# A change to a kernel

A Trainium2 kernel in raw Bass. Each change is traced through the code before it is run; then its result is given, and at the end why.

## The inputs

From the reference program:

~~~python
D_MODEL = 1024
BATCH = 1
SEQ = 128
DEPTH = 2
DEC_BATCH = 1
DEC_SEQ = 512
PAST_LEN = 128
GRID_W = 64
HEAD_DIM = 64
N_RET_HEADS = 8
N_NA_HEADS = 8
RET_WIDTH = N_RET_HEADS * HEAD_DIM
NA_WIDTH = N_NA_HEADS * HEAD_DIM
MIX_WIDTH = RET_WIDTH + NA_WIDTH
IN_WIDTH = 4 * RET_WIDTH + 3 * NA_WIDTH
D_FF = 2816
CONV_W = 3
CHUNK = 128
NA_KH_MAX = 8
NA_KW = 16
NA_QB = 16
NA_KB = 2 * NA_KW
ATTN_QBLOCK = 128
ROPE_BASE = 10000.0
EPS = 1e-6
NEG_INF = -1e9
kernel_name = "hymba_retention_natten_prefix_dit"
_drawn_inputs = setup_inputs
def setup_inputs(seed: int = 0) -> dict:
    key = jax.random.key(seed)
    ks = jax.random.split(key, 24)
    f32 = jnp.float32
    def nrm(k, shape, scale):
        return scale * jax.random.normal(k, shape, f32)
    decay_base = jnp.log(jnp.power(2.0, 5.0 + jnp.arange(N_RET_HEADS, dtype=f32)) - 1.0)
    return {
        'x_prompt': nrm(ks[0], (BATCH, SEQ, D_MODEL), 1.0),
        'x_sample': nrm(ks[1], (DEC_BATCH, DEC_SEQ, D_MODEL), 1.0),
        'c': nrm(ks[2], (DEC_BATCH, D_MODEL), 1.0),
        'cache_na_k': nrm(ks[3], (DEC_BATCH, DEPTH, PAST_LEN, N_NA_HEADS, HEAD_DIM), 1.0),
        'cache_na_v': nrm(ks[4], (DEC_BATCH, DEPTH, PAST_LEN, N_NA_HEADS, HEAD_DIM), 1.0),
        'state_ret_fwd': nrm(ks[5], (DEC_BATCH, DEPTH, N_RET_HEADS, HEAD_DIM, HEAD_DIM), 0.5),
        'state_ret_bwd': nrm(ks[6], (DEC_BATCH, DEPTH, N_RET_HEADS, HEAD_DIM, HEAD_DIM), 0.5),
        'c_ctx': nrm(ks[7], (D_MODEL,), 1.0),
        'ada_w': nrm(ks[8], (DEPTH, D_MODEL, 6 * D_MODEL), 0.5 * D_MODEL ** -0.5),
        'ada_b': nrm(ks[9], (DEPTH, 6 * D_MODEL), 0.02),
        'g_pre_mix': 1.0 + nrm(ks[10], (DEPTH, D_MODEL), 0.05),
        'g_post_mix': 1.0 + nrm(ks[11], (DEPTH, D_MODEL), 0.05),
        'g_pre_ffn': 1.0 + nrm(ks[12], (DEPTH, D_MODEL), 0.05),
        'g_post_ffn': 1.0 + nrm(ks[13], (DEPTH, D_MODEL), 0.05),
        'w_in': nrm(ks[14], (DEPTH, D_MODEL, IN_WIDTH), D_MODEL ** -0.5),
        'ret_decay_fwd': decay_base + nrm(ks[15], (DEPTH, N_RET_HEADS), 0.1),
        'ret_decay_bwd': decay_base + nrm(ks[16], (DEPTH, N_RET_HEADS), 0.1),
        'na_rpb': nrm(ks[17], (DEPTH, N_NA_HEADS, 2 * NA_KH_MAX - 1, 2 * NA_KW - 1), 0.5),
        'w_out': nrm(ks[18], (DEPTH, MIX_WIDTH, D_MODEL), MIX_WIDTH ** -0.5),
        'w_up': nrm(ks[19], (DEPTH, D_MODEL, 2 * D_FF), D_MODEL ** -0.5),
        'conv_w': nrm(ks[20], (DEPTH, CONV_W, 2 * D_FF), CONV_W ** -0.5),
        'conv_b': nrm(ks[21], (DEPTH, 2 * D_FF), 0.02),
        'w_down': nrm(ks[22], (DEPTH, D_FF, D_MODEL), D_FF ** -0.5),
    }
def setup_inputs(seed=0):
    import zlib
    import numpy as np
    out = dict(_drawn_inputs(seed))
    spreads = {}
    factors = {'state_ret_fwd': 8.0, 'state_ret_bwd': 8.0, 'conv_b': 5.187}
    for name, (base, spread) in spreads.items():
        noise = np.random.default_rng([zlib.crc32(name.encode()), seed]).standard_normal(out[name].shape)
        drawn = base * np.exp(spread * noise) if base else spread * noise
        out[name] = jnp.asarray(drawn.astype(out[name].dtype))
    for name, factor in factors.items():
        out[name] = (out[name] * factor).astype(out[name].dtype)
    return out
~~~

## The kernel

This version passes the check below. Parts that the changes do not touch are left out, as marked.

~~~python
from contextlib import ExitStack
import numpy as np
import concourse.bass as bass
# ... lines 4 to 10 stand in the diff
P = 128
D = 1024
DEPTH = 2
CTX = 128
LAT = 512
TOK = CTX + LAT
NT = TOK // P
# ... lines 18 to 20 left out
DH = 64
H = 8
HP = H // 2
# ... lines 24 to 26 left out
W = 512
# ... lines 28 to 31 left out
BIG = 3.0e38
# ... lines 33 to 39 stand in the diff
G_IN = NB_IN * 4
# ... lines 41 to 83 left out
def build(nc, t):
    with ExitStack() as ctx:
        def sem(name):
            return ctx.enter_context(nc.semaphore(name))
        def sb(name, shape, dt=F32, stack=ctx):
            return stack.enter_context(nc.sbuf_tensor(name, shape, dt))
        x = sb("x", [P, NT, D])
        raw = sb("raw", [P, SLOTS, 1024])
        w_hi = sb("w_hi", [P, SLOTS, 1024], F32R)
# ... lines 93 to 100 stand in the diff
        ada_sq = sb("ada_sq", [P, D])
        par = sb("par", [P, NPAR])
        mod = sb("mod", [P, ADA, 2])
# ... lines 104 to 111 stand in the diff
        ctx_v = sb("ctx_v", [P, H, DH])
# ... lines 113 to 118 left out
        gn = sb("gn", [P, 4, NT, H])
# ... lines 120 to 127 left out
        with ExitStack() as s:
            y_ffn = sb("y_ffn", [P, NT, W], F32, s)
            zt_ffn = sb("zt_ffn", [P, D], F32, s)
        aT_lo = sb("aT_lo", [P, KD, TOK], F32R)
# ... lines 132 to 161 stand in the diff
            diag = sb("diag", [P, NT, P], F32, s)
            tf = sb("tf", [P, 2, TOK], F32, s)
            y_mix = sb("y_mix", [P, NT, W], F32, s)
# ... lines 165 to 172 left out
        bank = [ctx.enter_context(nc.psum_tensor(f"bank{i}", [P, 512], F32)) for i in range(8)]
        CTX_BANK = (4, 7)
        PER, PRIME, LEAD = {}, {}, {}
        def counted(name, per, prime=0, lead=0):
            s_ = sem(name)
            PER[s_], PRIME[s_], LEAD[s_] = per, prime, lead
            return s_
# ... lines 180 to 188 left out
        par_in = counted("par_in", 16 * 6)
        bias_in = counted("bias_in", 16)
# ... lines 191 to 197 stand in the diff
        pre_std = counted("pre_std", 2 * NT)
# ... lines 199 to 206 left out
        rope_done = counted("rope_done", 2 * NT)
# ... lines 208 to 230 stand in the diff
        bias_done = counted("bias_done", NBIAS)
# ... lines 232 to 267 left out
        def at(s_, layer, n):
            return layer * PER[s_] + (n + PRIME[s_] + LEAD[s_])
# ... lines 270 to 279 left out
        halves = [(DH * (h % 2), h // 2) for h in range(H)]
# ... lines 281 to 284 left out
        qk_blocks = [0, 1, 5, 6]
# ... lines 286 to 292 stand in the diff
            sp_.dma_start(cond[:].rearrange("p c d -> p (c d)"), t["cond"].to_broadcast([P, 2 * D])).then_inc(cond_in, 16)
            sp_.wait_ge(primed, 1)
            def stream(layer, first, last):
                with sp_.Fori(first, last) as r:
# ... lines 297 to 307 left out
            with sp_.Fori(0, DEPTH) as layer:
                lay = bass.ds(layer, 1)
                for dst, src in [(par[:], t["par"][lay].rearrange("o p n -> p (o n)")),
# ... lines 311 to 314 left out
                                 (ctx_v[:, :, 0:DH], t["ctx_v"][lay].rearrange("o p h d -> (o p) h d"))]:
                    sp_.dma_start(dst, src).then_inc(par_in, 16)
                stream(layer, 0, BIAS_ROUND)
                sp_.dma_start(bias_raw[:], t["bias"][lay].rearrange("o p n -> p (o n)")).then_inc(bias_in, 16)
# ... lines 319 to 324 stand in the diff
                    tt, p0 = 1 + r // 2, GRID_W * (r % 2)
                    for jb in range(NQB):
                        sp_.dma_start(vt[CB * r:CB * (r + 1), 1 + jb, :, 0:DH],
# ... lines 328 to 330 left out
                sp_.wait_ge(in_copied, at(in_copied, layer, 4 * NT + 1))
                sp_.dma_start(t["nk"][lay].rearrange("o p n -> (o p) n"), tm[:, 0, :]).then_inc(kv_out, 16)
                stream(layer, BIAS_ROUND + 4, ROUNDS)
            for tt in range(NT):
                sp_.wait_ge(x_done, DEPTH * 2 * NT + NT + tt + 1)
                dst = t["yp"] if tt == 0 else t["ys"][(tt - 1) * P:tt * P, :]
# ... lines 337 to 348 stand in the diff
                        bias[:, :, e_, :].rearrange("p h (r c) -> p h r c", c=CB),
# ... lines 350 to 357 stand in the diff
            return w_used, at(w_used, layer, 4 * b + 4)
# ... lines 359 to 377 left out
        def blk(ap):
            return ap.rearrange("p (a q) -> p a q", a=4)
# ... lines 380 to 384 left out
        def _(act):
# ... lines 386 to 394 left out
            def pre_norm(w, layer):
                for tt in range(NT):
# ... lines 397 to 400 left out
                    act.activation(std[:, tt:tt + 1], ssq[:, 0, tt:tt + 1], ACT.Sqrt, bias=eps[:],
                                   scale=1.0 / D).then_inc(pre_std, 1)
# ... lines 403 to 405 left out
                for k in range(KD):
                    i = KD * w + k
                    act.wait_ge(norm_mod, at(norm_mod, layer, i + 1))
# ... lines 409 to 429 stand in the diff
                if b == 6:
                    act.wait_ge(v_moved, at(v_moved, layer, PER[v_moved]))
                    act.wait_ge(kv_out, at(kv_out, layer, 32))
                for tt in range(NT):
                    act.wait_ge(qk_tp, at(qk_tp, layer, NT * qk_blocks.index(b) + tt + 1))
# ... lines 435 to 449 left out
            def half_squares(w, n, layer):
                for tt in range(NT):
# ... lines 452 to 457 left out
                    if n == 1:
                        act.wait_ge(y_base, at(y_base, layer, w + 1))
                        act.activation(std[:, tt:tt + 1], ssq[:, 1, tt:tt + 1], ACT.Sqrt, bias=base[:, tt:tt + 1],
                                       scale=1.0 / D).then_inc(post_std, 1)
            with act.Fori(0, DEPTH) as the_layer:
                layer = stage(act, the_layer)
                pre_norm(0, layer)
                act.wait_ge(lg_step, at(lg_step, layer, LG_ABS))
                act.activation(lgt[:, 2, :], lgt[:, 1, :], ACT.Exp, scale=-1.0).then_inc(lg_exp, 1)
                for b in range(NB_IN):
                    layer = stage(act, the_layer)
                    if b - 1 in qk_blocks:
                        qk_evac(b - 1, layer)
# ... lines 471 to 482 stand in the diff
                        act.wait_ge(*tile_done(b, tt, layer))
                        src = bank[in_bank(b, tt)][:]
                        if b == 3:
                            act.activation(sg[:, tt, :], src, ACT.Silu).then_inc(in_copied, 1)
                            continue
                        if b == 2:
                            act.activation(vt[:, tt, :, 0:DH], src.rearrange("p (h d) -> p h d", h=H),
                                           ACT.Copy).then_inc(in_copied, 1)
                        else:
                            act.activation((vn if b == 4 else tm)[:, tt, :], src, ACT.Copy).then_inc(in_copied, 1)
# ... lines 493 to 516 stand in the diff
                layer = stage(act, the_layer)
                for tt in range(NT):
                    act.wait_ge(mix_tp, at(mix_tp, layer, tt + 1))
                    act.activation(aT_hi[:, 0:HP, tt * P:(tt + 1) * P], blk(bank[MIX_BANKS[tt]][:]),
                                   ACT.Copy).then_inc(mix_hi, 1)
# ... lines 522 to 591 left out
        def _(dve):
# ... lines 593 to 655 left out
            def decays(layer):
# ... lines 657 to 681 left out
                dve.scalar_tensor_tensor(T[3], T[3], 1.0, T[1], ALU.add, ALU.mult).then_inc(lg_step, 1)
                n += 1
                dve.tensor_scalar(T[2], lg_in, 0.0, None, ALU.min).then_inc(lg_step, 1)
                n += 1
                after()
                dve.scalar_tensor_tensor(lg[:].rearrange("p a h -> p (a h)"), T[3], -2.0, T[2], ALU.mult,
# ... lines 688 to 694 stand in the diff
                                    ).then_inc(lg_step, 1)
            def rotate(b, layer):
                for tt in range(NT):
                    ps_ = bank[in_bank(b, tt)]
                    dve.wait_ge(*tile_done(b, tt, layer))
# ... lines 700 to 707 stand in the diff
                    src = ps_[:].rearrange("p (h g e f) -> p h g e f", h=H, g=2, e=2)
                    swp = t1[:, 1, :].rearrange("p (h g e f) -> p h g e f", h=H, g=2, e=2)
                    sin = rope[:, 1, tt - 1, :].rearrange("p (g e f) -> p g e f", g=2, e=2)
                    if tt > 1:
                        dve.wait_ge(rope_done, at(rope_done, layer, NT * b + tt))
                    dve.tensor_tensor(t1[:, 0, :].rearrange("p (h d) -> p h d", h=H),
                                      ps_[:].rearrange("p (h d) -> p h d", h=H),
                                      rope[:, 0, tt - 1, :].unsqueeze(1).to_broadcast([P, H, DH]),
                                      ALU.mult).then_inc(rope_part, 1)
                    for e_ in range(2):
                        dve.tensor_tensor(swp[:, :, :, e_, :], src[:, :, :, 1 - e_, :],
                                          sin[:, :, e_, :].unsqueeze(1).to_broadcast([P, H, 2, 16]),
# ... lines 720 to 791 stand in the diff
# ... lines 792 to 821 left out
            with dve.Fori(0, DEPTH) as the_layer:
# ... lines 823 to 829 left out
                for b in range(NB_IN):
                    layer = stage(dve, the_layer)
                    col = ADA_FIRST + 4 * (b + 1)
# ... lines 833 to 835 left out
                    ada(col + 1, layer)
                    split_lo(4 * (b + 1) + 2, layer)
                    if b < 2:
# ... lines 839 to 848 stand in the diff
                        ada(col + 3, layer)
# ... lines 850 to 853 left out
                for tt in range(NT):
                    dve.wait_ge(mix_hi, at(mix_hi, layer, tt + 1))
                    dst = (slice(None), slice(0, HP), slice(tt * P, (tt + 1) * P))
# ... lines 857 to 861 left out
                for i in range(NU + 6):
# ... lines 863 to 887 left out
                    if 1 <= i <= NU:
                        u = i - 1
                        n = P * (1 + len(key_blocks(UNITS[u][0])[0]))
                        sum_, r_ = esum[:, u % 4, 0:1], 2 * u
# ... lines 892 to 959 left out
        def _(pe):
# ... lines 961 to 978 left out
            def qk_transposes(b, tts, layer):
# ... lines 980 to 984 left out
                for tt in tts:
# ... lines 986 to 991 left out
                    i_.then_inc(qk_tp, 1)
            def bank_free(b, tt, layer):
                if b == 0:
                    if tt == 4:
                        pe.wait_ge(norm_mod, at(norm_mod, layer, KD))
# ... lines 997 to 1005 stand in the diff
                        pe.wait_ge(gn_read, at(gn_read, layer, NT))
# ... lines 1007 to 1009 left out
                if tt < 2 and b - 2 in qk_blocks:
                    pe.wait_ge(qk_T, at(qk_T, layer, NT * qk_blocks.index(b - 2) + NT))
# ... lines 1012 to 1018 left out
            def in_granule(b, q, layer):
                g = 4 * b + q
                pe.wait_ge(*freed(stream_of(g), layer))
                for tt in range(NT):
                    if q == 0:
                        bank_free(b, tt, layer)
                    out, tok = bank[in_bank(b, tt)], slice(tt * P, (tt + 1) * P)
                    for kk in range(2):
# ... lines 1027 to 1029 left out
                        i_ = mm3(out[:], aT_hi[:, k, tok], aT_lo[:, k, tok],
                                 w_hi[:, g % 4, kk * W:(kk + 1) * W], w_lo[:, g % 4, kk * W:(kk + 1) * W],
                                 k == 0, k == KD - 1)
                    if tt == NT - 1:
# ... lines 1034 to 1090 stand in the diff
                part = slice(hs, hs + DH)
# ... lines 1092 to 1095 left out
                if jb == NQB:
                    pe.matmul(out[:, 0:P], qT[part, a, 0:P], kT[part, a, 0:P], start=True, stop=True).then_inc(na_s, 1)
# ... lines 1098 to 1115 left out
            def na_values(u, layer):
                jb, h = UNITS[u]
                keys, _ = key_blocks(jb)
                hs, a = halves[h]
# ... lines 1120 to 1138 left out
            with pe.Fori(0, DEPTH) as the_layer:
# ... lines 1140 to 1239 left out
                for n in range(2):
# ... lines 1241 to 1245 left out
                    def down_tile(i, tt):
                        for kk, kt in enumerate(DOWN_KT[i]):
                            q = kt % 4
                            tok = slice(tt * P, (tt + 1) * P)
# ... lines 1250 to 1273 left out
def constants():
# ... lines 1275 to 1279 left out
    for g, p in enumerate((pos // GRID_W, pos % GRID_W)):
        ang = p[:, None].astype(f) * inv[None, :]
        cos[:, g] = np.cos(ang)[:, None]
        sin[:, g, 0], sin[:, g, 1] = -np.sin(ang), np.sin(ang)
# ... lines 1284 to 1292 stand in the diff
    ok = np.stack([k < c + half,
                   k - CB >= c - half,
                   (k >= c - half) & (k < c + half),
# ... lines 1296 to 1302 stand in the diff
    f = np.float32
    a["xp"], a["xs"] = inp["x_prompt"][0], inp["x_sample"][0]
    a["cond"] = np.stack([inp["c_ctx"], inp["c"][0]]).reshape(1, 2 * D)
# ... lines 1306 to 1359 left out
~~~

## The check

Each version is built for the chip and then run in the instruction-level simulator with its race detector on. The run must end, and the outputs must be finite and agree with the reference within bounds. A version can fail by a data race, a semaphore race, a deadlock, NaN or inf, wrong values, a read of memory that it has not written, or a refusal by the build. The simulator fills memory that was never written with NaN and refuses most reads of bytes that still belong to an earlier tile. The race detector takes semaphore waits and drains, with what follows from them, as order. Queue order serves between TensorE's matmuls and transposes, except in the row-tile case below; on another engine it does not order a compute instruction's write after an earlier compute instruction's read, whatever the distance. It also counts as data races, when nothing orders them, two engines on one PSUM bank and 32-partition quadrant, reads included; two matmuls from different row tiles of one tiling mode into one bank and quadrant; and two Pool instructions in which different Q7 cores both read or both write the same 16 partitions, the cores being counted from each operand's start partition. A wait on an engine's compute instruction covers its earlier compute instructions. Most reads of SBUF or PSUM bytes last written under another tensor's name are refused, padding included.

## Change 1, to the kernel above

~~~diff
--- before.py
+++ after.py
@@ -4,7 +4,6 @@
 from concourse import mybir
 F32 = mybir.dt.float32
 F32R = mybir.dt.float32r
-F16 = mybir.dt.float16
 ACT = mybir.ActivationFunctionType
 ALU = mybir.AluOpType
 AX = mybir.AxisListType
@@ -33,7 +32,7 @@
 SCALE = DH ** -0.5
 CB = 16
 NQB = GRID_W // CB
-DIST = 7 * P
+NC = NT - 1
 SLOTS = 4
 ADA = 6 * KD
 ADA_FIRST = 2 * KD
@@ -93,8 +92,8 @@
         w_lo = sb("w_lo", [P, SLOTS, 1024], F32R)
         ident = sb("ident", [P, P])
         rope = sb("rope", [P, 2, NT - 1, DH])
-        dist = sb("dist", [P, DIST], F16)
-        qpos = sb("qpos", [P, 2, LAT], F16)
+        dist = sb("dist", [P, 2, P])
+        qpos = sb("qpos", [P, 2, P])
         kpos = sb("kpos", [P, 2])
         masks = sb("masks", [P, NBIAS, CB])
         cond = sb("cond", [P, 2, D])
@@ -104,8 +103,8 @@
         dec = sb("dec", [P, 2, H])
         lgt = sb("lgt", [P, 4, 2 * H])
         lg = sb("lg", [P, 2, H])
-        nlg = sb("nlg", [P, H])
         lgp = sb("lgp", [P, 2, HP])
+        cdec = sb("cdec", [P, 2, HP])
         kdec = sb("kdec", [P, 2, H])
         st0 = sb("st0", [P, 2, HP, DH])
         ctx_kT = sb("ctx_kT", [P, HP, P])
@@ -132,30 +131,26 @@
         with ExitStack() as s:
             qT = sb("qT", [P, HP, TOK], F32, s)
             with ExitStack() as s2:
-                xc = sb("xc", [P, NT, W], F32, s2)
-            with ExitStack() as s2:
                 vn = sb("vn", [P, NT, W], F32, s2)
             kT = sb("kT", [P, HP, TOK], F32, s)
             vt = sb("vt", [P, NT, H, DH], F32, s)
             sg = sb("sg", [P, NT, W], F32, s)
             with ExitStack() as s2:
-                xsq = sb("xsq", [P, NT, W], F32, s2)
-            with ExitStack() as s2:
                 t1 = sb("t1", [P, 2, W], F32, s2)
             with ExitStack() as s2:
-                toe = sb("toe", [P, 2, DIST], F32, s2)
-                qf = sb("qf", [P, 2, 2, LAT], F32, s2)
-                pr = sb("pr", [P, 4, LAT], F32, s2)
-                kp = sb("kp", [P, H, DH], F32, s2)
-                kd = sb("kd", [P, 2, H, DH], F32, s2)
+                dtab = sb("dtab", [P, 2, HP, P], F32, s2)
+                qexp = sb("qexp", [P, HP, 2, P], F32, s2)
+                qf = sb("qf", [P, 2, HP, 2, P], F32, s2)
+                pr = sb("pr", [P, 2, 2, HP, P], F32, s2)
+                sst = sb("sst", [P, NC - 1, 2, HP, DH], F32, s2)
+                kdc = sb("kdc", [P, H, DH], F32, s2)
             with ExitStack() as s2:
                 bias_raw = sb("bias_raw", [P, H * ROWS, 3 * CB], F32, s2)
                 bias = sb("bias", [P, H, NBIAS, P], F32, s2)
                 stt = sb("stt", [P, W], F32, s2)
                 with ExitStack() as s3:
-                    oT = sb("oT", [P, HP, TOK], F32, s3)
-                with ExitStack() as s3:
                     tm = sb("tm", [P, NT, W], F32, s3)
+                    kdf = sb("kdf", [P, 2, H, DH], F32, s3)
                 sp = sb("sp", [P, 4, W], F32, s2)
                 pt = sb("pt", [P, 2, W], F32, s2)
         with ExitStack() as s:
@@ -191,7 +186,7 @@
         kv_out = counted("kv_out", 16 * 3)
         v_moved = counted("v_moved", 16 * (1 + ROWS * NQB))
         mod_done = counted("mod_done", 5)
-        lg_step = counted("lg_step", 19)
+        lg_step = counted("lg_step", 18)
         lg_exp = counted("lg_exp", 1)
         kdec_done = counted("kdec_done", 1)
         pre_sq = counted("pre_sq", 2 * NT)
@@ -208,23 +203,23 @@
         in_copied = counted("in_copied", 5 * NT)
         qk_tp = counted("qk_tp", 4 * NT)
         qk_T = counted("qk_T", 4 * NT)
-        kp_done = counted("kp_done", 1)
-        kd_done = counted("kd_done", 1)
-        toe_lin = counted("toe_lin", H)
-        toe_min = counted("toe_min", H)
-        toe_exp = counted("toe_exp", H)
-        toe_done = counted("toe_done", H)
-        qf_exp = counted("qf_exp", HP)
-        qf_done = counted("qf_done", HP)
-        ret_s = counted("ret_s", 5 * H)
-        ret_p = counted("ret_p", 5 * H)
-        ret_av = counted("ret_av", 5 * H)
-        ret_oT = counted("ret_oT", HP + 1)
-        ret_tp = counted("ret_tp", NT)
+        kd_done = counted("kd_done", 8)
+        dt_lin = counted("dt_lin", 3)
+        dt_exp = counted("dt_exp", 1)
+        dt_done = counted("dt_done", 1)
+        qexp_done = counted("qexp_done", 1)
+        qf_done = counted("qf_done", NC)
+        inc_mm = counted("inc_mm", NC - 1)
+        sst_mul = counted("sst_mul", NC - 1)
+        sst_done = counted("sst_done", NC - 1)
+        ret_s = counted("ret_s", 2 * NT)
+        ret_p = counted("ret_p", 2 * NT)
+        ret_o = counted("ret_o", NT)
         st_mm = counted("st_mm", 1)
         st_done = counted("st_done", 1)
         gn_read = counted("gn_read", NT)
-        gn_step = counted("gn_step", 5 * NT)
+        gn_sum = counted("gn_sum", 4 * NT)
+        gn_step = counted("gn_step", 3 * NT)
         gn_sq = counted("gn_sq", NT)
         gn_std = counted("gn_std", NT)
         ret_done = counted("ret_done", NT)
@@ -286,7 +281,8 @@
         GB_BANKS = [5, 6, 7, 4]
         MIX_BANKS = [3, 4, 5, 6, 3]
         NA_BANKS = [0, 1, 2, 7]
-        RET_BANKS = [5, 6, 7, 2, 3]
+        RET_BANKS = [(6, 7), (4, 5)]
+        RET_OUT = [(2, 3), (0, 1)]
         out_bank = [[0, 1, 2, 3, 4], [5, 6, 7, 0, 1]]
         @block.sync
         def _(sp_):
@@ -319,6 +315,7 @@
                 sp_.wait_ge(st_done, at(st_done, layer, 1))
                 sp_.dma_start(t["st"][lay].rearrange("o p n -> (o p) n"), stt[:]).then_inc(kv_out, 16)
                 sp_.wait_ge(in_copied, at(in_copied, layer, 3 * NT))
+                sp_.wait_ge(ret_done, at(ret_done, layer, NT))
                 sp_.dma_start(t["nv"][lay].rearrange("o p n -> (o p) n"), vn[:, 0, :]).then_inc(kv_out, 16)
                 sp_.dma_start(vt[:, 0, :, 0:DH], vn[:, 0, :].rearrange("p (h d) -> p h d", h=H)).then_inc(v_moved, 16)
                 for r in range(ROWS):
@@ -337,12 +334,38 @@
                 sp_.dma_start(dst, x[:, tt, :]).then_inc(y_out, 16)
             sp_.wait_ge(y_out, 16 * NT)
             sp_.wait_ge(kv_out, 16 * 3 * DEPTH)
+        MOD_PRE, MOD_ALL = 2, 5
+        LG_ABS, LG_ALL = 2, 18
         @block.gpsimd
         def _(pool):
             for n, (s_, k) in enumerate((s_, k) for s_, k in PRIME.items() if k):
                 pool.memset(prime[:, n:n + 1], 0.0).then_inc(s_, k)
             pool.memset(eps[:], EPS).then_inc(primed, 1)
+            def exponents(dst, d):
+                return pool.tensor_tensor(
+                    dst, dist[:, d, :].unsqueeze(1).unsqueeze(1).to_broadcast([P, 2, HP, P]),
+                    lg[:, d, :].rearrange("p (i e) -> p e i", e=2).unsqueeze(3).to_broadcast([P, 2, HP, P]), ALU.mult)
             with pool.Fori(0, DEPTH) as layer:
+                pool.wait_ge(lg_step, at(lg_step, layer, LG_ALL))
+                exponents(dtab[:], 0).then_inc(dt_lin, 1)
+                exponents(pr[:, 0], 1).then_inc(dt_lin, 1)
+                pool.wait_ge(dt_lin, at(dt_lin, layer, 2))
+                pool.tensor_tensor(dtab[:], dtab[:], pr[:, 0], ALU.add).then_inc(dt_lin, 1)
+                def decayed(dst, tt, d):
+                    return pool.tensor_tensor(dst, tm[:, tt, :].rearrange("p (h d) -> p h d", h=H),
+                                              kdec[:, d, :].unsqueeze(2).to_broadcast([P, H, DH]), ALU.mult)
+                pool.wait_ge(kdec_done, at(kdec_done, layer, 1))
+                pool.wait_ge(rope_done, at(rope_done, layer, 2 * NT))
+                pool.wait_ge(qk_tp, at(qk_tp, layer, 2 * NT))
+                for dst, tt in ((kdc[:], 0), (kdf[:, 0], 2), (kdf[:, 1], 3)):
+                    decayed(dst, tt, 0).then_inc(kd_done, 1)
+                decayed(tm[:, 1, :].rearrange("p (h d) -> p h d", h=H), 1, 0).then_inc(kd_done, 1)
+                pool.wait_ge(kd_done, at(kd_done, layer, 3))
+                for tt in (4, 3, 2, 0):
+                    decayed(tm[:, tt, :].rearrange("p (h d) -> p h d", h=H), tt, 1).then_inc(kd_done, 1)
+                pool.wait_ge(dt_exp, at(dt_exp, layer, 1))
+                pool.tensor_tensor(dtab[:], dtab[:], ident[:].unsqueeze(1).unsqueeze(1).to_broadcast([P, 2, HP, P]),
+                                   ALU.add).then_inc(dt_done, 1)
                 pool.wait_ge(bias_in, at(bias_in, layer, 16))
                 for e_, part in enumerate([1, 0, 1, 2, 1]):
                     pool.tensor_tensor(
@@ -350,8 +373,6 @@
                         bias_raw[:].rearrange("p (h r) k -> p h r k", h=H)[:, :, :, part * CB:(part + 1) * CB],
                         masks[:, e_, :].unsqueeze(1).unsqueeze(1).to_broadcast([P, H, ROWS, CB]),
                         ALU.add).then_inc(bias_done, 1)
-        MOD_PRE, MOD_ALL = 2, 5
-        LG_ABS, LG_ALL = 2, 19
         def tile_done(b, tt, layer):
             if tt < NT - 1:
                 return in_done, at(in_done, layer, (NT - 1) * b + tt + 1)
@@ -409,21 +430,17 @@
                     act.activation(aT_hi[:, k, :], tf[:, k % 2, :], ACT.Copy).then_inc(norm_hi, 1)
                 for g in range(first + 2, first + 4):
                     split_hi(g, layer)
-            def toe_table(h, layer):
-                if h >= 2:
-                    act.wait_ge(ret_p, at(ret_p, layer, 5 * (h - 1)))
-                act.activation(toe[:, h % 2, :], dist[:], ACT.Copy, scale=lg[:, 0, h:h + 1]).then_inc(toe_lin, 1)
-                act.wait_ge(toe_min, at(toe_min, layer, h + 1))
-                act.activation(toe[:, h % 2, :], toe[:, h % 2, :], ACT.Exp).then_inc(toe_exp, 1)
-            def query_decay(a, layer):
-                if a >= 2:
-                    act.wait_ge(ret_av, at(ret_av, layer, 10 * (a - 1)))
-                act.activation(qf[:, a % 2, 0, :], qpos[:, 0, :], ACT.Exp, scale=lgp[:, 0, a:a + 1])
-                act.activation(qf[:, a % 2, 1, :], qpos[:, 1, :], ACT.Exp,
-                               scale=lgp[:, 1, a:a + 1]).then_inc(qf_exp, 1)
-            def pair_out(a, layer):
-                act.wait_ge(ret_av, at(ret_av, layer, 10 * (a + 1)))
-                act.activation(oT[:, a, 0:LAT], bank[a % 2][:], ACT.Copy).then_inc(ret_oT, 1)
+            def decay_tables(layer):
+                act.wait_ge(lg_step, at(lg_step, layer, LG_ALL))
+                for d in range(2):
+                    act.activation(kdec[:, d, :], lg[:, d, :], ACT.Exp, scale=kpos[:, d:d + 1])
+                act.activation(cdec[:], lgp[:], ACT.Exp, scale=float(P)).then_inc(kdec_done, 1)
+                for a in range(HP):
+                    for d in range(2):
+                        i_ = act.activation(qexp[:, a, d, :], qpos[:, d, :], ACT.Exp, scale=lgp[:, d, a:a + 1])
+                i_.then_inc(qexp_done, 1)
+                act.wait_ge(dt_lin, at(dt_lin, layer, 3))
+                act.activation(dtab[:], dtab[:], ACT.Exp).then_inc(dt_exp, 1)
             def qk_evac(b, layer):
                 dst = qT if b in (0, 5) else kT
                 scale = SCALE if b in (0, 5) else 1.0
@@ -471,12 +488,7 @@
                     for q in range(3):
                         split_hi(4 * (b + 1) + q, layer)
                     if b == 3:
-                        act.wait_ge(lg_step, at(lg_step, layer, LG_ALL))
-                        for d in range(2):
-                            i_ = act.activation(kdec[:, d, :], lg[:, d, :], ACT.Exp, scale=kpos[:, d:d + 1])
-                        i_.then_inc(kdec_done, 1)
-                        toe_table(0, layer)
-                        query_decay(0, layer)
+                        decay_tables(layer)
                     for tt in range(NT):
                         if b < 2:
                             break
@@ -493,24 +505,15 @@
                     split_hi(4 * (b + 1) + 3, layer)
                     if b == 3:
                         layer = stage(act, the_layer)
-                        for h in range(H):
-                            if h + 1 < H:
-                                toe_table(h + 1, layer)
-                            if h % 2 == 0 and h // 2 + 1 < HP:
-                                query_decay(h // 2 + 1, layer)
-                            if h % 2 and h > 1:
-                                pair_out(h // 2 - 1, layer)
-                        pair_out(HP - 1, layer)
-                        act.activation(oT[:, :, LAT:TOK], blk(bank[4][:]), ACT.Copy).then_inc(ret_oT, 1)
                         for i in range(NT):
                             tt = (i + 1) % NT
                             act.wait_ge(gn_read, at(gn_read, layer, i + 1))
-                            act.activation(xsq[:, tt, :], xc[:, tt, :], ACT.Square).then_inc(gn_sq, 1)
+                            act.activation(tm[:, tt, :], vt[:, tt].rearrange("p h d -> p (h d)"), ACT.Square).then_inc(gn_sq, 1)
                         act.wait_ge(st_mm, at(st_mm, layer, 1))
                         act.activation(stt[:], bank[5][:], ACT.Copy).then_inc(st_done, 1)
                         for i in range(NT):
                             tt = (i + 1) % NT
-                            act.wait_ge(gn_step, at(gn_step, layer, 2 * NT + i + 1))
+                            act.wait_ge(gn_step, at(gn_step, layer, i + 1))
                             act.activation(gn[:, 3, tt, :], gn[:, 2, tt, :], ACT.Sqrt, bias=eps[:],
                                            scale=1.0 / DH).then_inc(gn_std, 1)
                 qk_evac(6, layer)
@@ -688,7 +691,6 @@
                                          ALU.add).then_inc(lg_step, 1)
                 n += 1
                 after()
-                dve.tensor_scalar(nlg[:], lg[:, 1, :], -1.0, None, ALU.mult).then_inc(lg_step, 1)
                 for p in range(2):
                     dve.tensor_copy(lgp[DH * p:DH * (p + 1), :, :],
                                     lg[DH * p:DH * (p + 1), :, :].rearrange("p a (i e) -> p a i e", e=2)[:, :, :, p]
@@ -700,8 +702,6 @@
                     if b == 1:
                         dve.wait_ge(qk_tp, at(qk_tp, layer, tt + 1))
                     if tt == 0:
-                        if b == 1:
-                            dve.tensor_copy(kp[:], ps_[:].rearrange("p (h d) -> p h d", h=H)).then_inc(kp_done, 1)
                         dve.tensor_copy(tm[:, 0, :], ps_[:]).then_inc(rope_done, 1)
                         continue
                     n = 3 * (4 * b + tt - 1)
@@ -720,72 +720,77 @@
                                           ALU.mult).then_inc(rope_part, 1)
                     dve.wait_ge(rope_part, at(rope_part, layer, n + 3))
                     dve.tensor_tensor(tm[:, tt, :], t1[:, 0, :], t1[:, 1, :], ALU.add).then_inc(rope_done, 1)
-            def toe_lower(h, layer):
-                dve.wait_ge(toe_lin, at(toe_lin, layer, h + 1))
-                dve.scalar_tensor_tensor(toe[:, h % 2, :], dist[:], nlg[:, h:h + 1], toe[:, h % 2, :],
-                                         ALU.mult, ALU.min).then_inc(toe_min, 1)
-            def toe_diagonal(h, layer):
-                dve.wait_ge(toe_exp, at(toe_exp, layer, h + 1))
-                dve.tensor_tensor(toe[:, h % 2, 3 * P:4 * P], toe[:, h % 2, 3 * P:4 * P], ident[:],
-                                  ALU.add).then_inc(toe_done, 1)
-            def decay_queries(a, layer):
-                dve.wait_ge(qf_exp, at(qf_exp, layer, a + 1))
-                dve.tensor_tensor(qf[:, a % 2, :, :], qf[:, a % 2, :, :],
-                                  qT[:, a, P:TOK].unsqueeze(1).to_broadcast([P, 2, LAT]), ALU.mult).then_inc(qf_done, 1)
+            def decay_queries(c, layer):
+                if c == 0:
+                    dve.wait_ge(qexp_done, at(qexp_done, layer, 1))
+                    dve.wait_ge(qk_T, at(qk_T, layer, 2 * NT))
+                if c >= 2:
+                    dve.wait_ge(ret_o, at(ret_o, layer, c - 1))
+                dve.tensor_tensor(qf[:, c % 2], qT[:, :, P + P * c:2 * P + P * c].unsqueeze(2).to_broadcast([P, HP, 2, P]),
+                                  qexp[:], ALU.mult).then_inc(qf_done, 1)
+            def chunk_states(layer):
+                dve.wait_ge(kdec_done, at(kdec_done, layer, 1))
+                dve.wait_ge(par_in, at(par_in, layer, 96))
+                for s in range(NC - 1):
+                    old = sst[:, s - 1] if s else st0[:]
+                    if s:
+                        dve.wait_ge(sst_done, at(sst_done, layer, s))
+                    dve.tensor_tensor(sst[:, s], old, cdec[:].unsqueeze(3).to_broadcast([P, 2, HP, DH]),
+                                      ALU.mult).then_inc(sst_mul, 1)
+                    dve.wait_ge(sst_mul, at(sst_mul, layer, s + 1))
+                    dve.wait_ge(inc_mm, at(inc_mm, layer, s + 1))
+                    dve.tensor_tensor(sst[:, s], bank[1 + s][:].rearrange("p (d a e) -> p d a e", d=2, a=HP), sst[:, s],
+                                      ALU.add).then_inc(sst_done, 1)
+            def weigh_scores(c, layer):
+                for e in range(2):
+                    dve.wait_ge(ret_s, at(ret_s, layer, 2 * c + e + 1))
+                    if c == 0:
+                        dve.wait_ge(dt_done, at(dt_done, layer, 1))
+                    if c >= 2:
+                        dve.wait_ge(ret_o, at(ret_o, layer, c - 1))
+                    dve.tensor_tensor(pr[:, c % 2, e], blk(bank[RET_BANKS[c % 2][e]][:]), dtab[:, e],
+                                      ALU.mult).then_inc(ret_p, 1)
             def retention(layer):
-                dve.wait_ge(kdec_done, at(kdec_done, layer, 1))
-                for d in range(2):
-                    i_ = dve.tensor_tensor(kd[:, d, :, :], kp[:], kdec[:, d, :].unsqueeze(2).to_broadcast([P, H, DH]),
-                                           ALU.mult)
-                i_.then_inc(kd_done, 1)
-                for h in range(H):
-                    if h + 1 < H:
-                        toe_lower(h + 1, layer)
-                    if h == 0:
-                        dve.wait_ge(toe_done, at(toe_done, layer, 1))
-                    for j in range(5):
-                        u = 5 * h + j
-                        n = LAT if j < 4 else P
-                        off = 3 * P - P * j if j < 4 else 3 * P
-                        dve.wait_ge(ret_s, at(ret_s, layer, u + 1))
-                        if u >= 4:
-                            dve.wait_ge(ret_av, at(ret_av, layer, u - 3))
-                        if j == 0 and h:
-                            dve.wait_ge(toe_done, at(toe_done, layer, h + 1))
-                        dve.tensor_tensor(pr[:, u % 4, 0:n], bank[RET_BANKS[j]][:, 0:n], toe[:, h % 2, off:off + n],
-                                          ALU.mult).then_inc(ret_p, 1)
-                    if h + 1 < H:
-                        toe_diagonal(h + 1, layer)
-                    if h % 2 == 0 and h // 2 + 1 < HP:
-                        decay_queries(h // 2 + 1, layer)
+                decay_queries(0, layer)
+                weigh_scores(0, layer)
+                chunk_states(layer)
+                for c in range(1, NT):
+                    if c < NC:
+                        decay_queries(c, layer)
+                    weigh_scores(c, layer)
+                    centre(c - 1, layer)
+                centre(NC, layer)
+            def centre(i, layer):
+                tt = (i + 1) % NT
+                dve.wait_ge(ret_o, at(ret_o, layer, i + 1))
+                for e in range(2):
+                    o = bank[RET_OUT[i % 2][e]][:, 0:HP * DH].rearrange("p (a d) -> p a d", a=HP)
+                    sum_ = gn[:, 0, tt, :].rearrange("p (a e) -> p e a", e=2)[:, e]
+                    mean = gn[:, 1, tt, :].rearrange("p (a e) -> p e a", e=2)[:, e]
+                    dve.tensor_reduce(sum_, o, AX.X, ALU.add).then_inc(gn_sum, 1)
+                    dve.wait_ge(gn_sum, at(gn_sum, layer, 4 * i + 2 * e + 1))
+                    dve.tensor_scalar(mean, sum_, -1.0 / DH, None, ALU.mult).then_inc(gn_sum, 1)
+                    dve.wait_ge(gn_sum, at(gn_sum, layer, 4 * i + 2 * e + 2))
+                    i_ = dve.tensor_tensor(vt[:, tt].rearrange("p (a e) d -> p e a d", e=2)[:, e], o,
+                                           mean.unsqueeze(2).to_broadcast([P, HP, DH]), ALU.add)
+                i_.then_inc(gn_read, 1)
             def group_norm(layer):
                 for i in range(NT):
                     tt = (i + 1) % NT
-                    dve.wait_ge(ret_tp, at(ret_tp, layer, i + 1))
-                    o = bank[(tt - 1) % NT][:].rearrange("p (h d) -> p h d", h=H)
-                    dve.tensor_reduce(gn[:, 0, tt, :], o, AX.X, ALU.add).then_inc(gn_step, 1)
-                    dve.wait_ge(gn_step, at(gn_step, layer, 2 * i + 1))
-                    dve.tensor_scalar(gn[:, 1, tt, :], gn[:, 0, tt, :], -1.0 / DH, None, ALU.mult).then_inc(gn_step, 1)
-                    dve.wait_ge(gn_step, at(gn_step, layer, 2 * i + 2))
-                    dve.tensor_tensor(xc[:, tt, :].rearrange("p (h d) -> p h d", h=H), o,
-                                      gn[:, 1, tt, :].unsqueeze(2).to_broadcast([P, H, DH]),
-                                      ALU.add).then_inc(gn_read, 1)
-                for i in range(NT):
-                    tt = (i + 1) % NT
                     dve.wait_ge(gn_sq, at(gn_sq, layer, i + 1))
-                    dve.tensor_reduce(gn[:, 2, tt, :], xsq[:, tt, :].rearrange("p (h d) -> p h d", h=H), AX.X,
+                    dve.tensor_reduce(gn[:, 2, tt, :], tm[:, tt, :].rearrange("p (h d) -> p h d", h=H), AX.X,
                                       ALU.add).then_inc(gn_step, 1)
                 for i in range(NT):
                     tt = (i + 1) % NT
-                    n = 3 * NT + 2 * i
+                    n = NT + 2 * i
                     dve.wait_ge(gn_std, at(gn_std, layer, i + 1))
                     dve.reciprocal(gn[:, 3, tt, :], gn[:, 3, tt, :]).then_inc(gn_step, 1)
                     dve.wait_ge(gn_step, at(gn_step, layer, n + 1))
-                    x3 = xc[:, tt, :].rearrange("p (h d) -> p h d", h=H)
+                    x3 = vt[:, tt]
                     dve.tensor_tensor(x3, x3, gn[:, 3, tt, :].unsqueeze(2).to_broadcast([P, H, DH]),
                                       ALU.mult).then_inc(gn_step, 1)
                     dve.wait_ge(gn_step, at(gn_step, layer, n + 2))
-                    dve.tensor_tensor(sg[:, tt, :], xc[:, tt, :], sg[:, tt, :], ALU.mult).then_inc(ret_done, 1)
+                    dve.tensor_tensor(sg[:, tt, :], vt[:, tt].rearrange("p h d -> p (h d)"), sg[:, tt, :], ALU.mult).then_inc(ret_done, 1)
             def post_norm(w, layer):
                 gb, y, z = (gb_ffn, y_ffn, zt_ffn) if w else (gb_mix, y_mix, zt)
                 dve.wait_ge(gb_done, at(gb_done, layer, 4 * w + 4))
@@ -839,10 +844,6 @@
                         rotate(b, layer)
                     if b == 2:
                         decays(layer)
-                    if b == 3:
-                        toe_lower(0, layer)
-                        toe_diagonal(0, layer)
-                        decay_queries(0, layer)
                     split_lo(4 * (b + 1) + 3, layer)
                     if b + 1 < NB_IN:
                         ada(col + 2, layer)
@@ -997,9 +998,9 @@
                     return
                 if b == 4:
                     if tt == 0:
-                        pe.wait_ge(ret_p, at(ret_p, layer, 5 * H))
+                        pe.wait_ge(ret_p, at(ret_p, layer, 2 * NT))
                     else:
-                        pe.wait_ge(gn_read, at(gn_read, layer, tt))
+                        pe.wait_ge(gn_read, at(gn_read, layer, NC if tt < 3 else NT))
                     return
                 if b == 5 and tt < 2:
                     if tt == 0:
@@ -1034,57 +1035,72 @@
                         i_.then_inc(w_used, 1)
                     elif q == 3:
                         i_.then_inc(in_done, 1)
-            def ret_scores(u, layer):
-                h, j = divmod(u, 5)
-                hs, a = halves[h]
-                part = slice(hs, hs + DH)
-                if u >= 5:
-                    pe.wait_ge(ret_p, at(ret_p, layer, u - 4))
-                if j < 4:
-                    i_ = pe.matmul(bank[RET_BANKS[j]][:], kT[part, a, P + P * j:2 * P + P * j], qT[part, a, P:TOK],
-                                   start=True, stop=True)
-                else:
-                    i_ = pe.matmul(bank[RET_BANKS[j]][:, 0:P], kT[part, a, 0:P], qT[part, a, 0:P], start=True, stop=True)
-                i_.then_inc(ret_s, 1)
-            def ret_values(u, layer):
-                h, j = divmod(u, 5)
-                hs, a = halves[h]
-                part = slice(hs, hs + DH)
-                out = bank[a % 2][part, :]
-                pe.wait_ge(ret_p, at(ret_p, layer, u + 1))
-                if j == 4:
-                    pe.matmul(bank[4][part, a * P:(a + 1) * P], vt[:, 0, h, 0:DH], pr[:, u % 4, 0:P], start=True,
-                              stop=True).then_inc(ret_av, 1)
-                    return
-                if j == 0:
-                    pe.wait_ge(qf_done, at(qf_done, layer, a + 1))
-                    if h % 2 == 0 and a >= 2:
-                        pe.wait_ge(ret_oT, at(ret_oT, layer, a - 1))
-                i_ = pe.matmul(out, vt[:, 1 + j, h, 0:DH], pr[:, u % 4, :], start=j == 0, stop=j == 3)
-                if j == 0:
-                    for d in range(2):
-                        i_ = pe.matmul(out, st0[part, d, a, :], qf[part, a % 2, d, :], start=False, stop=False)
-                i_.then_inc(ret_av, 1)
+            def ret_scores(c, layer):
+                tok = slice(P + P * c, 2 * P + P * c) if c < NC else slice(0, P)
+                if c == 1:
+                    pe.wait_ge(in_copied, at(in_copied, layer, 2 * NT))
+                if c >= 2:
+                    pe.wait_ge(ret_p, at(ret_p, layer, 2 * c - 2))
+                for a in range(HP):
+                    for e in range(2):
+                        part = slice(DH * e, DH * (e + 1))
+                        i_ = pe.matmul(bank[RET_BANKS[c % 2][e]][:, a * P:(a + 1) * P], kT[part, a, tok], qT[part, a, tok],
+                                       start=True, stop=True)
+                        if a == HP - 1:
+                            i_.then_inc(ret_s, 1)
+            def ret_increments(s, layer):
+                pe.wait_ge(in_copied, at(in_copied, layer, NT + s + 2))
+                pe.wait_ge(kd_done, at(kd_done, layer, (5, 6, 7)[s]))
+                for d in range(2):
+                    tt = 1 + s if d == 0 else NC - s
+                    kd = tm[:, tt, :].rearrange("p (h d) -> p h d", h=H) if d or s == 0 else kdf[:, s - 1]
+                    for h in range(H):
+                        hs, a = halves[h]
+                        col = (HP * d + a) * DH
+                        i_ = pe.matmul(bank[1 + s][hs:hs + DH, col:col + DH], kd[:, h, :], vt[:, tt, h, :],
+                                       start=True, stop=True)
+                i_.then_inc(inc_mm, 1)
+            def ret_values(c, layer):
+                pe.wait_ge(ret_p, at(ret_p, layer, 2 * c + 2))
+                if c == 0:
+                    pe.wait_ge(sst_done, at(sst_done, layer, NC - 1))
+                if c < NC:
+                    pe.wait_ge(qf_done, at(qf_done, layer, c + 1))
+                if c >= 2:
+                    pe.wait_ge(gn_read, at(gn_read, layer, c - 1))
+                for h in range(H):
+                    hs, a = halves[h]
+                    part = slice(hs, hs + DH)
+                    out = bank[RET_OUT[c % 2][h % 2]][:, a * DH:(a + 1) * DH]
+                    i_ = pe.matmul(out, pr[:, c % 2, h % 2, a, :], vt[:, (c + 1) % NT, h, :], start=True, stop=c == NC)
+                    if c < NC:
+                        for d in range(2):
+                            s = c if d == 0 else NC - 1 - c
+                            old = sst[part, s - 1, d, a, :] if s else st0[part, d, a, :]
+                            i_ = pe.matmul(out, qf[part, c % 2, a, d, :], old, start=False, stop=d == 1)
+                i_.then_inc(ret_o, 1)
             def retention(layer):
                 pe.wait_ge(par_in, at(par_in, layer, 96))
-                pe.wait_ge(in_copied, at(in_copied, layer, 2 * NT))
-                for u in range(5 * H + 3):
-                    if u < 5 * H:
-                        ret_scores(u, layer)
-                    if u >= 3:
-                        ret_values(u - 3, layer)
-                pe.wait_ge(kd_done, at(kd_done, layer, 1))
-                pe.wait_ge(ret_p, at(ret_p, layer, 5 * H))
+                pe.wait_ge(qk_T, at(qk_T, layer, 2 * NT))
+                pe.wait_ge(in_copied, at(in_copied, layer, NT))
+                ret_scores(0, layer)
+                for s in range(NC - 1):
+                    ret_increments(s, layer)
+                for c in range(NT):
+                    if c < NC:
+                        ret_scores(c + 1, layer)
+                    else:
+                        ret_ctx_states(layer)
+                    ret_values(c, layer)
+            def ret_ctx_states(layer):
+                pe.wait_ge(kd_done, at(kd_done, layer, 8))
+                pe.wait_ge(ret_p, at(ret_p, layer, 2 * NC))
                 for d in range(2):
                     for h in range(H):
-                        i_ = pe.matmul(bank[5][DH * d:DH * (d + 1), h * DH:(h + 1) * DH], kd[:, d, h, :],
+                        kd = tm[:, 0, :].rearrange("p (h d) -> p h d", h=H) if d else kdc[:]
+                        i_ = pe.matmul(bank[5][DH * d:DH * (d + 1), h * DH:(h + 1) * DH], kd[:, h, :],
                                        vt[:, 0, h, 0:DH], start=True, stop=True)
                 i_.then_inc(st_mm, 1)
-                pe.wait_ge(ret_oT, at(ret_oT, layer, HP + 1))
-                for i in range(NT):
-                    for a in range(HP):
-                        i_ = pe.transpose(bank[i][:, a * P:(a + 1) * P], oT[:, a, i * P:(i + 1) * P], ident[:])
-                    i_.then_inc(ret_tp, 1)
             def na_scores(u, layer):
                 jb, h = UNITS[u]
                 hs, a = halves[h]
@@ -1284,9 +1300,8 @@
     rope = np.stack([cos.reshape(LAT, DH), sin.reshape(LAT, DH)])
     rope = rope.reshape(2, NT - 1, P, DH).transpose(2, 0, 1, 3)
     p = np.arange(P)
-    dist = np.arange(DIST)[None, :] - 3 * P - p[:, None]
-    i = np.arange(LAT)
-    qpos = np.broadcast_to(np.stack([i + 1, LAT - i])[None], (P, 2, LAT))
+    dist = np.maximum(np.stack([p[None, :] - p[:, None], p[:, None] - p[None, :]], 1), 0)
+    qpos = np.broadcast_to(np.stack([p + 1, P - p])[None], (P, 2, P))
     kpos = np.stack([P - 1 - p, p], 1)
     c, k = p[:, None] % CB, np.arange(CB)[None, :]
     half = CB // 2
@@ -1296,7 +1311,7 @@
                    k + CB < c + half,
                    k >= c - half], 1)
     masks = np.where(ok, 0.0, NEG)
-    return {n: np.ascontiguousarray(v, dtype=np.float16 if n in ("dist", "qpos") else f) for n, v in
+    return {n: np.ascontiguousarray(v, dtype=f) for n, v in
             dict(ident=np.eye(P), rope=rope, dist=dist, qpos=qpos, kpos=kpos, masks=masks).items()}
 def layout(inp):
     a = constants()
~~~

### Trace

1. The diff, hunk by hunk.
- `F16` and `DIST` go; `NC = 4`.
- `dist` and `qpos` become fp32 `[P, 2, P]`; `nlg` goes, `cdec` comes.
- `xc`, `xsq`, `oT` go. One scope now holds `dtab, qexp, qf, pr, sst, kdc`; `kdf` follows `tm`.
- Semaphores: `lg_step` 18, `kd_done` 8, `gn_step` 15, new `dt_*`, `inc_mm`, `sst_*`, `ret_o`, `gn_sum`.
- `RET_BANKS` (6,7),(4,5); `RET_OUT` (2,3),(0,1).
- SP waits `ret_done` before the moves into `vt`.
- Pool builds `dtab`, `pr[:, 0]`, `kdc`, `kdf`, and decays `tm` in place.
- ACT: `decay_tables`; squares go from `vt` into `tm`.
- DVE: `decay_queries`, `chunk_states` (banks 1 to 3), `weigh_scores`, `centre` (writes `vt`).
- PE: `bank_free` for b = 4, chunked retention.
- Constants reshaped.

2. Counts per layer. `lg_step` loses the `nlg` increment: 19 - 1 = 18 = `LG_ALL`. `kd_done` is 3 + 1 + 4 = 8. `gn_sum` is 5 x 4 = 20, `gn_step` is 5 + 10 = 15, `ret_s` and `ret_p` are 10. All agree with the declared constants.

3. Aliasing, bytes per partition from the base of the inner scopes.
- Retention scope: `dtab` 0-4096, `qexp` -8192, `qf` -16384, `pr` -24576, `sst` -30720, `kdc` -32768.
- Bias scope: `bias_raw` 64 x 48 x 4 = 12288 (`ROWS` = 512/64 = 8); `bias` 8 x 5 x 128 x 4 = 20480, to 32768; `stt` to 34816; then `tm` and `kdf`.
- So `tm`, `kdf` and `stt` lie above the retention scope, while `t1` (0-4096) shares bytes with `dtab`.

4. Can Pool's first write of `dtab` meet DVE's read of `t1`? DVE's `rotate(1)` ends with `tensor_tensor(tm[:, tt, :], t1[:, 0, :], t1[:, 1, :])`, and `decays` comes later, at b == 2. Pool waits for `lg_step` 18, a later DVE instruction, which covers the earlier ones. `qexp` on ACT sits behind the same wait.

5. Pool against Pool. In `exponents`, `decayed` and the adds, every operand starts at partition 0, spans 128 and lies in SBUF, so each Q7 core keeps its 16 partitions. The Trainium skill, GPSIMD Engine Reference, warns that consecutive Pool instructions are no barrier between Q7 cores, and the check takes no queue order on Pool even within one core, so the waits matter. `kd_done` 3 separates the reads of `tm` 0, 2, 3 from the in-place writes of 4, 3, 2, 0. `qk_tp` 10 covers PE's transposes of blocks 0 and 1, and `rope_done` 10 covers the writes of `tm`.

6. `ret_increments`. Pool's increments run: kdc 1, kdf0 2, kdf1 3, tm1 4, tm4 5, tm3 6, tm2 7, tm0 8.
- s = 0 reads `tm` 1 and 4 and waits for 5.
- s = 1 reads `kdf[0]` and `tm` 3 and waits for 6.
- s = 2 reads `kdf[1]` and `tm` 2 and waits for 7.
- `ret_ctx_states` waits for 8.
`vt` is written at `in_copied` 1-5 (b = 2), and retention waits for 5.

7. May the increments write banks 1 to 3? `in_copied` 6-10 are the Silu reads of block 3. The s trips wait for 7, 8, 9, that is tt = 1, 2, 3, and `ret_scores(1)` waits for 10 before writing banks 4 and 5. That needs `in_bank` to put no later tile of block 3 into these banks, but `in_bank` is left out. The old `in_copied` 10 wait at the start is gone. `ret_scores(0)` on banks 6 and 7 has `qk_T` 10 and `in_copied` 5 behind it. Its two row halves go to different banks, as do those of `ret_values`, where `h % 2` picks both the half and the bank.

8. Accumulation in `ret_values`. Each head opens with `start=True` and finishes its two additions before the next head starts in that bank. The Trainium skill, PSUM — Partial Sum Buffer, says such a start clears bits and not data, so finished columns survive. `sst_done` 3 frees banks 2 and 3 for c = 0 and bank 1 for c = 1; bank 0 is covered by `in_copied` 10. From c = 2 on, `gn_read` c - 1 frees the pair.

9. `pr[:, 0]` as scratch. Pool's add reads it (`dt_lin` 3); the chain `dt_exp`, `dt_done` leads to `weigh_scores(0)`, which waits `dt_done` 1 before writing it.

10. `vt` in place. `centre(i)` writes tile (i+1) % 5 after `ret_o` i + 1, which covers PE's increments and `ret_values(i)`. `ret_ctx_states` reads tile 0 before `ret_values(4)`, and `centre(4)` waits `ret_o` 5. ACT's squares overwrite `tm` after `gn_read` i + 1; tile 0 comes at `gn_read` 5. The normalising write follows `gn_std`, after the squares' reads. SP's moves wait `ret_done` 5.

11. Deadlock by hand. PE order: S0, inc0-2, S1, V0, S2, V1, S3, V2, S4, V3, ctx, V4. DVE order: dq0, ws0, states, dq1, ws1, centre0, dq2, ws2, centre1, dq3, ws3, centre2, ws4, centre3, centre4. V0 needs `ret_p` 2 and `sst_done` 3, both produced before ws1. V2 needs `gn_read` 1 and `ret_p` 6; ws2 needs S2 and `ret_o` 1. V4 needs `ret_p` 10 and `gn_read` 3. No cycle appears.

12. Bank 5. `ret_ctx_states` waits `ret_p` 8, the last read of banks 4 and 5. ACT reads bank 5 after `st_mm`. Bank 4 is no longer read after ws3, so `ret_p` 10 frees it for b = 4, tt = 0.

13. Does Pool's bias work overwrite live retention bytes? `bias` (12288-32768) covers part of `qf`, and `pr`, `sst`, `kdc`; `bias_raw` covers `dtab`. Pool waits only `bias_in`. SP issues that DMA after `stream(layer, 0, BIAS_ROUND)`. The old retention scope lay on the same bytes, so the order has to come through the stream's slot waits and PE's b = 4 granules, which wait `ret_p` 10 and `gn_read` 4 or 5. `BIAS_ROUND` and the stream body are left out. Once PE is in block 4, V4 and ws4 are covered.

14. Values. With L = 128, the forward key decay is 127 - p and the query decay is i + 1, a total of the true distance. `sst[s] = old * cdec + inc` is the state after chunk s. Chunk c takes `sst[c-1]` forward and `sst[2-c]` backward, with `st0` at the ends. `dtab[e, a]` takes head 2a + e through `"(i e) -> e i"`. The diagonal is exp(0) + `ident` = 2, as before. `dist` and `qpos` change shape only in printed lines, and their load is left out.

15. Weighing. No printed line yields a certain fault. The riskiest new access is the in-place write of `vt` followed by SP's moves, closed by `sp_.wait_ge(ret_done, ...)`. Next is Pool's `dtab` over `t1`, closed by the `lg_step` wait. Steps 7 and 13 rest on unseen lines; a fault there would be a data race. The forecast is a pass.

Verdict before the run: it passes the check (chance of passing: 66 in 100).

### Result

The version passed the check. It also gave the right result on a Trainium2 chip.

## Why change 1 passed

A near version failed with a data race:

~~~text
PsumBankConflict: PSUM bank conflict (core 0): PE WRITE(bank0) and the earlier PE WRITE(bank0) both use PSUM bank 0, partitions 0-31, and nothing orders them: the earlier instruction is PE instruction #627 and engine PE is only synchronized with PE instructions through #616. PSUM collision: two Tensor Engine matmuls from different row tiles (stationary operands at SBUF partitions 0 and 64, tiling mode 64x128) write the same PSUM bank quadrant (partitions 0-127 and 0-127) without ordering. The PE array runs different row tiles of one tiling mode concurrently; on trn2 this is NRT error 1004 (PSUM_COLLISION) at 4 or more fp32 columns per matmul and silently wrong sums at 1-2 columns.
[cut]
~~~

From that version to this one (the hunks that bear on the fault; 7 others are left out):

~~~diff
--- before.py
+++ after.py
@@ -286,4 +283,5 @@
         NA_BANKS = [0, 1, 2, 7]
         RET_BANKS = [(6, 7), (4, 5)]
+        RET_OUT = [(2, 3), (0, 1)]
         out_bank = [[0, 1, 2, 3, 4], [5, 6, 7, 0, 1]]
         @block.sync
@@ -1063,8 +1067,10 @@
                 if c < NC:
                     pe.wait_ge(qf_done, at(qf_done, layer, c + 1))
+                if c >= 2:
+                    pe.wait_ge(gn_read, at(gn_read, layer, c - 1))
                 for h in range(H):
                     hs, a = halves[h]
                     part = slice(hs, hs + DH)
-                    out = bank[c][:, h * DH:(h + 1) * DH]
+                    out = bank[RET_OUT[c % 2][h % 2]][:, a * DH:(a + 1) * DH]
                     i_ = pe.matmul(out, pr[:, c % 2, h % 2, a, :], vt[:, (c + 1) % NT, h, :], start=True, stop=c == NC)
                     if c < NC:
~~~

The weakest place is the PSUM target in `ret_values`. For c < `NC` each head adds two matmuls whose stationary operand is `qf[part, c % 2, a, d, :]`, with `part` starting at partition 0 for even heads and 64 for odd heads. These are two row tiles of one tiling mode.

The rule comes from the Trainium skill, PSUM — Partial Sum Buffer: TensorE writes from different row tiles of one tiling mode into one bank and quadrant collide, and software has to order them. The message agrees with the page, and the check grants no queue order across row tiles of one tiling mode in one bank and quadrant.

The near version had `out = bank[c][:, h * DH:(h + 1) * DH]`, so at c = 0 all 8 heads wrote bank 0 over 128 partitions, 64 columns each, with no wait inside the head loop. The message names bank 0, stationary operands at partitions 0 and 64, and mode 64x128. The pair is likely the `qf` matmuls of heads 0 and 1; disjoint columns do not separate them.

This version has `out = bank[RET_OUT[c % 2][h % 2]][:, a * DH:(a + 1) * DH]`. `h % 2` picks both half and bank: even heads write banks 2 and 0, odd heads 3 and 1. Reuse two chunks later is held by `pe.wait_ge(gn_read, at(gn_read, layer, c - 1))`.

The trace in hindsight. Step 7 decided it: "`h % 2` picks both the half and the bank" names the line that the near version lacked. Step 15 left that line out of its ranking and put the in-place `vt` write first.

Step 12 most likely goes wrong in its last sentence, which puts tile 0 of block 4 in bank 4. The kernel before the change holds that tile by `ret_p` alone, while its `group_norm` reads `bank[4]` up to `gn_read` 5, so bank 4 would have raced there. The tile more likely lies in bank 6 or 7, whose last read is `ret_p` 10; the verdict does not change.

Steps that rested on left-out lines: step 3 took `NBIAS` as 5 and `ROWS` as 8; steps 7 and 12 assumed which banks `in_bank` gives for blocks 3 and 4; step 13 assumed an order through `BIAS_ROUND` and the stream body; step 14 lacked the load of `dist` and `qpos`. The simulator pass shows that none of these hides a fault that the check finds; it does not show which banks `in_bank` gives. The chip run shows right values, not the ordering itself.

To carry over. When a change puts the outputs of several heads into PSUM and their matmuls, in one tiling mode, take operands from partitions 0 and 64, check that each row half has its own bank or quadrants or that a wait or an explicit drain separates the halves. Disjoint columns of one bank and TensorE queue order do not do it.
